# A change to a kernel

A Trainium2 kernel in raw Bass. Each change is traced through the code before it is run; then its result is given, and at the end why.

## The inputs

From the reference program:

~~~python
D_MODEL = 1024
BATCH = 1
SEQ = 512
DEPTH = 1
DEC_BATCH = 1
DEC_SEQ = 32
PAST_LEN = 512
CHUNK = 64
HEAD_DIM = 64
A_HEADS = 8
A_KV = 2
A_GROUP = A_HEADS // A_KV
WINDOW = 128
WIN_CHUNKS = WINDOW // CHUNK
BAND = (WIN_CHUNKS + 1) * CHUNK
B_HEADS = 8
B_KV = 2
B_GROUP = B_HEADS // B_KV
IDX_HEADS = 8
IDX_DIM = 64
TOPK_MAX = 256
Q_BLOCK = 128
N_BUCKETS = 32
MAX_DIST = 128
PLE_DIM = 256
N_GROUPS = 4
EXP_PER_GROUP = 8
N_EXPERTS = N_GROUPS * EXP_PER_GROUP
TOP_K_IN_GROUP = 2
D_EXPERT = 512
MOE_BLOCK = 128
EPS = 1e-6
ATTN_SCALE = HEAD_DIM ** -0.5
IDX_SCALE = IDX_DIM ** -0.5
IDX_HEAD_SCALE = IDX_HEADS ** -0.5
A_Q_W = A_HEADS * HEAD_DIM
A_KV_W = A_KV * HEAD_DIM
B_Q_W = B_HEADS * HEAD_DIM
B_KV_W = B_KV * HEAD_DIM
IDX_Q_W = IDX_HEADS * IDX_DIM
IN_WIDTHS = (A_Q_W, A_KV_W, A_KV_W, B_Q_W, B_KV_W, B_KV_W, IDX_Q_W, IDX_DIM, IDX_HEADS, D_MODEL, D_MODEL)
IN_SPLITS = tuple(int(v) for v in np.cumsum(IN_WIDTHS)[:-1])
IN_W = int(sum(IN_WIDTHS))
~~~

The reference program's inputs, by name, type and shape:

~~~text
x_prompt: float32 [1, 512, 1024]
x_sample: float32 [1, 32, 1024]
cache_win_k: float32 [1, 1, 128, 2, 64]
cache_win_v: float32 [1, 1, 128, 2, 64]
cache_k: float32 [1, 1, 512, 2, 64]
cache_v: float32 [1, 1, 512, 2, 64]
cache_idx_k: float32 [1, 1, 512, 64]
p_prompt: float32 [1, 1, 512, 256]
p_sample: float32 [1, 1, 32, 256]
rel_bias: float32 [32, 16]
g_attn: float32 [1, 1024]
w_in: float32 [1, 1024, 4168]
attn_sink: float32 [1, 8]
w_branch_a: float32 [1, 512, 1024]
w_branch_b: float32 [1, 512, 1024]
w_out: float32 [1, 1024, 1024]
g_ffn: float32 [1, 1024]
w_group: float32 [1, 1024, 4]
b_group: float32 [1, 4]
w_router: float32 [1, 1024, 32]
b_router: float32 [1, 32]
w_up: float32 [1, 32, 1024, 512]
w_gate: float32 [1, 32, 1024, 512]
w_down: float32 [1, 32, 512, 1024]
g_ple: float32 [1, 1024]
w_ple_gate: float32 [1, 1024, 1024]
w_ple: float32 [1, 256, 1024]
g_final: float32 [1024]
~~~

## The kernel

This version passes the check below. Parts that the changes do not touch are left out, as marked.

~~~python
from contextlib import ExitStack
import math
import numpy as np
import concourse.bass as bass
from concourse import mybir
F32 = mybir.dt.float32
BF16 = mybir.dt.bfloat16
F32R = mybir.dt.float32r
I32 = mybir.dt.int32
U32 = mybir.dt.uint32
ALU = mybir.AluOpType
ACT = mybir.ActivationFunctionType
AX = mybir.AxisListType.X
P = 128
D = 1024
KD = D // P
NP = 512
NS = 32
NT = NP + NS
# ... lines 20 to 24 left out
PAST = 512
CHUNK = 64
HD = 64
HEADS = 8
KV = 2
HG = HEADS // KV
WIN = 128
TOPK_P = min(256, NP // 4)
TOPK_S = min(256, (PAST + NS) // 4)
# ... lines 34 to 36 left out
TW = 256
PLE = 256
GROUPS, PER = 4, 8
EXPERTS = GROUPS * PER
DE = 512
QW = 256
CHUNKS = 2 * D // QW
EPS = 1e-6
BIG = -1e37
OUT = -3.0e38
TAKEN = -3.4e38
IW_SCALE = HEADS ** -0.5 * HD ** -0.5
BLK = 64
MAIN = EXPERTS * BLK
OVER = 2 * NT // BLK
COLS = EXPERTS + OVER
PLACES = 3
PAIRS = EXPERTS // 2
# ... lines 55 to 61 stand in the diff
C_QA, C_KVA, C_QB, C_KVB, C_IQ, C_IK, C_GA, C_GB = 0, 512, 768, 1280, 1536, 2048, 2120, 3144
IKW = HD + HEADS
INPUTS = ['x_prompt', 'x_sample', 'cache_win_k', 'cache_win_v', 'cache_k', 'cache_v', 'cache_idx_k', 'p_prompt',
          'p_sample', 'rel_bias', 'g_attn', 'w_in', 'attn_sink', 'w_branch_a', 'w_branch_b', 'w_out', 'g_ffn',
          'w_group', 'b_group', 'w_router', 'b_router', 'w_up', 'w_gate', 'w_down', 'g_ple', 'w_ple_gate', 'w_ple',
          'g_final']
OUTPUTS = [('y_prompt', (1, NP, D)), ('y_sample', (1, NS, D)),
           ('new_win_k_prompt', (1, 1, WIN, KV, HD)), ('new_win_v_prompt', (1, 1, WIN, KV, HD)),
           ('new_k_prompt', (1, 1, NP, KV, HD)), ('new_v_prompt', (1, 1, NP, KV, HD)),
           ('new_idx_k_prompt', (1, 1, NP, HD)),
           ('new_win_k_sample', (1, 1, NS, KV, HD)), ('new_win_v_sample', (1, 1, NS, KV, HD)),
           ('new_k_sample', (1, 1, NS, KV, HD)), ('new_v_sample', (1, 1, NS, KV, HD)),
# ... lines 74 to 86 left out
        self.slot, self.fill, self.by, self.out, self.before = slot, fill, by, out, before
def ring(uses, slots):
    said, done, order = {}, {}, []
    for n, (name, by) in enumerate(uses):
        done[by] = done.get(by, 0) + 1
        before = (order[n - slots].by, order[n - slots].out) if n >= slots else None
        said[name] = Use(n % slots, n + 1, by, done[by], before)
        order.append(said[name])
    return said, done
NORMS = [('act', 1), ('dve', 1), ('act', 2), ('act', 3), ('act', 4)]
BLOCKS = [1, 2, 3, 's']
# ... lines 98 to 104 stand in the diff
    [('table', 'dve')] + [(('ikw', t), 'dve') for t in range(TILES)]
    + [(('kv', t), 'act') for t in range(TILES)], 2)
UNITS, GROUP_OF, GROUP_UNITS, SET_OF, SET_LAST = [], [], [], [], []
for _br in 'ab':
    for _b in ([0, 1, 2, 3, 's'] if _br == 'a' else [3, 2, 's', 1, 0]):
        GROUP_UNITS.append([])
        for _j in range(KV if _b == 's' else HEADS):
# ... lines 112 to 129 left out
def unit_keys(br, b):
    if b == 's':
        return WIN + NS if br == 'a' else PAST + NS
# ... lines 133 to 153 left out
def _program(nc, A, ctx):
    free_from = [(nc.sbuf_base + 31) // 32 * 32]
    twins = {}
    def twin(v, stage, lo, hi):
        t = nc.alloc_sbuf_tensor_at(name=f"{v.name}_{stage}_{lo}", shape=[P, hi - lo], dtype=F32R,
# ... lines 159 to 167 left out
        at = v.offset - v.offset // v.ap[0][0] * v.ap[0][0]
        for lo, hi, t in twins[(v.tensor.name, stage)]:
# ... lines 170 to 172 left out
    def sem(name):
        return ctx.enter_context(nc.semaphore(name))
# ... lines 175 to 180 left out
    before = sb("before", [P, P], BF16)
    onesb = sb("onesb", [P, P], BF16)
    gains = sb("gains", [P, 3, KD])
# ... lines 184 to 186 left out
    sink_in = sb("sink_in", [P, HEADS])
    stat = sb("stat", [P, 4, 10, HEADS])
# ... lines 189 to 195 left out
    for lo, hi in ((0, 24), (24, 32.5), (32.5, 56.5), (56.5, 65), (70.5, 78.5), (80, 97), (97.25, 114.25), (114.25, 139.25)):
        twin(arena, "merge", int(lo * 256), int(hi * 256))
    for lo, hi in ((0, 16), (16, 32), (32.5, 48.5), (48.5, 56.5), (68.5, 73), (80, 97), (97.25, 114.25)):
        twin(arena, "front", int(lo * 256), int(hi * 256))
    for lo, hi in ((0, 32.5), (80, 112), (131.25, 139.25)):
        twin(arena, "gate", int(lo * 256), int(hi * 256))
    def at(kb, dims, dt=F32):
        n = int(np.prod(dims)) * (2 if dt == BF16 else 4) // 4
        lo = int(kb * 256)
# ... lines 205 to 216 left out
    toep_a = at(32.5, [HEADS, TW + 4])
    toep_b = at(40.625, [HEADS, NP])
    toep_sa = at(56.75, [KV, WIN + NS + 4])
    toep_sb = at(58.125, [KV, PAST + NS])
    kaT = at(76.5, [NP + WIN + NS])
    kbT = at(64, [NP + PAST + NS])
    ikT = at(68.5, [NP + PAST + NS])
    ik_hi = at(48.5, [NP + PAST + NS])
    msk = at(73, [P + 256 + 384 + 512 + PAST + NS], BF16)
    MSK = {0: (0, P), 1: (P, 256), 2: (P + 256, 384), 3: (P + 640, 512), 's': (P + 1152, PAST + NS)}
    qx = at(80, [HEADS, NT])
    qb = at(97.25, [HEADS, NT])
# ... lines 229 to 231 left out
    score = hb[:, 0:3 * (PAST + NS)].rearrange("p (b n) -> p b n", b=3)
    rl = hb[:, 2304:2304 + 3 * (PAST + NS)].rearrange("p (b n) -> p b n", b=3)
    pT_sb = [hb[:, 2048 * k:2048 * (k + 1)].rearrange("p (h b s n) -> p h b s n", h=KV, b=4, s=2) for k in range(2)]
    pT_s = [hb[:, 2048 * k:2048 * k + KV * 5 * P].rearrange("p (h b n) -> p h b n", h=KV, b=5) for k in range(2)]
    pr = [at(131.25 + 2.125 * k, [PAST + NS]) for k in range(3)] + [hb[:, 4 * D:4 * D + PAST + NS]]
    pr += [at(109.75 + 2.125 * k, [PAST + NS]) for k in range(2)]
    inv_of = at(105.75, [HEADS, P])
# ... lines 239 to 244 left out
    score_s = xf[:, :, :].rearrange("p t n -> p (t n)")[:, KD * NT:KD * NT + PAST + NS]
    def block_score(b):
        if b == 's':
            return NS, PAST + NS, score_s[0:NS, :]
        return P, P * (b + 1), score[:, BLOCKS.index(b), 0:P * (b + 1)]
# ... lines 250 to 278 left out
        lo, hi = pool
# ... lines 280 to 321 left out
    ot_nov, ot_end, ot_d, ot_zero = (over_rt([EXPERTS]) for _ in range(4))
# ... lines 323 to 341 left out
    def wide(slot):
        return ps[:, 2 * slot:2 * slot + 2, :].rearrange("p b n -> p (b n)")
# ... lines 344 to 350 left out
    def banks(w, lo=0, hi=P):
        return w[lo:hi].rearrange("p (a n) -> p a n", a=2)[:, :, 0:HALF]
    ys = nc.dram_tensor("expert_rows", [4 * NT, D // 2], F32, kind="Internal").ap()
# ... lines 354 to 360 stand in the diff
    toep_moved = sem("toep_moved")
    consts_ready = sem("consts_ready")
    q_high, ik_high = sem("q_high"), sem("ik_high")
    f_high, f_split, sw_high, sw_split = (sem(n) for n in ["f_high", "f_split", "sw_high", "sw_split"])
    wide_full, wide_out = sem("wide_full"), {'dve': sem("wide_out_dve"), 'act': sem("wide_out_act")}
# ... lines 366 to 371 left out
    masks_ready, toep_ready = sem("masks_ready"), sem("toep_ready")
# ... lines 373 to 416 left out
    def _(sp):
        def load(dst, src, s):
            sp.dma_start(dst, src).then_inc(s, 16)
# ... lines 420 to 427 stand in the diff
        load(slab_ikw, w_in[:, :, C_IK:C_IK + IKW], slab_in['ikw'])
        load(slab_kvb, w_in[:, :, C_KVB:C_KVB + 256], slab_in['kvb'])
        for by, count in (NORMS[1], NORMS[-1]):
# ... lines 431 to 437 left out
        load(w_rt[:, :, 0:GROUPS], A['w_group'][0].rearrange("(p c) n -> p c n", c=KD), consts_in)
        load(w_rt[:, :, GROUPS:], A['w_router'][0].rearrange("(p c) n -> p c n", c=KD), consts_in)
        load(b_rt[:, 0:GROUPS], A['b_group'].to_broadcast([P, GROUPS]), consts_in)
# ... lines 441 to 446 stand in the diff
        load(slab_kva, w_in[:, :, C_KVA:C_KVA + 256], slab_in['kva'])
        sp.wait_ge(wide_full, WIDE[('iq', 3)].fill)
        load(slab[0], w_in[:, :, C_QB:C_QB + 512], slab_in['qb'])
        sp.wait_ge(narrow_full, NARROW[('kv', 4)].fill)
        load(slab[1], w_in[:, :, C_QA:C_QA + 512], slab_in['qa'])
        sp.wait_ge(toep_moved, 16)
        for br, dst in ((0, toep_a[:, :, 0:TW]), (1, toep_b[:, :, NP - TW:NP])):
            load(dst, bass.AP(tensor=toep_d.tensor, offset=toep_d[HEADS * br].offset + P,
                              ap=[[DIST - 1, P], [P * DIST, HEADS], [1, TW]]), toep_moved)
        for hh in range(HG):
            for br, dst in ((0, toep_sa[:, :, 0:WIN + NS]), (1, toep_sb[:, :, PAST - WIN:PAST + NS])):
                load(dst[32 * hh:32 * hh + NS],
                     bass.AP(tensor=toep_d.tensor, offset=toep_d[HEADS * br + hh].offset + P,
                             ap=[[DIST - 1, NS], [HG * P * DIST, KV], [1, WIN + NS]]), toep_moved)
        def load_chunk(q):
            k, col = q % 2, q % 4 * QW
            load(c_gate[k], w_in[:, :, (C_GA, C_GB)[q // 4] + col:(C_GA, C_GB)[q // 4] + col + QW], chunk_in[k])
            for g in range(KV):
                load(c_br[k][g * HD:(g + 1) * HD], A[('w_branch_a', 'w_branch_b')[q // 4]][0].rearrange(
                    "(g h d) n -> g d h n", g=KV, h=HG)[g][:, :, col:col + QW], chunk_in[k])
        sp.wait_ge(wide_full, WIDE[('qa', 3)].fill)
# ... lines 468 to 559 left out
        for i, t in enumerate(LAST_ORDER[:-1]):
# ... lines 561 to 570 left out
    def _(pool):
        n = [0]
        def link(ins):
            n[0] += 1
            ins.then_inc(pool_step, 1)
            pool.wait_ge(pool_step, n[0])
        link(pool.memset(ident[:, :], 0.0))
        link(pool.affine_select(out=ident[:, :], in_=ident[:, :], compare_op=ALU.not_equal, fill=1.0, base=0,
                                pattern=[[-1, P]], channel_multiplier=1))
        link(pool.memset(onesb[:, :], 1.0))
        link(pool.tensor_copy(identb[:, :], ident[:, :]))
        link(pool.affine_select(out=before[:, :], in_=onesb[:, :], compare_op=ALU.is_gt, fill=0.0, base=0,
                                pattern=[[1, P]], channel_multiplier=-1))
        link(pool.memset(nrm[:, 30:31], 1.0))
        pool.affine_select(out=nrm[:, 30:31], in_=nrm[:, 30:31], compare_op=ALU.is_ge, fill=0.0, base=-HEADS,
# ... lines 586 to 606 left out
        def query_weights_low(first, s, dst):
            for m in range(4):
                pool.wait_ge(sw_high, first + m)
# ... lines 610 to 615 stand in the diff
            store(A[nm + '_sample'][0, 0].rearrange("s k d -> s (k d)"), kv_b[0:NS, 4, c:c + P])
        for nm, c in (('new_win_k', 0), ('new_win_v', P)):
            store(A[nm + '_prompt'][0, 0].rearrange("s k d -> s (k d)"), kv_a[:, 3, c:c + P])
# ... lines 619 to 626 stand in the diff
            n = min(4, j + 1)
            first = j + 1 - n
            pool.wait_ge(inv_step, s + 1)
            if g >= 1:
                pool.wait_ge(inv_full, g)
            pool.tensor_tensor(inv_of[:, first:first + n, :], ident[:, :].unsqueeze(1).to_broadcast([P, n, P]),
                               stat[:, 3, g, first:first + n].unsqueeze(2).to_broadcast([P, n, P]), ALU.mult)\
# ... lines 634 to 660 left out
        pool.sem_inc(rt_consts, 1)
# ... lines 662 to 683 left out
        with pool.If(n_over > 0):
            with pool.Fori(0, n_over) as k:
                pool.wait_ge(ov['index'], k + 1)
                pool.sem_inc(ov['seen'], 1)
                gather(xs[0][0:BLK], gather_now[0:BLK], ov['xs_in'])
                pool.wait_ge(ov['ye_ready'], k + 1)
                pool.sem_inc(ov['seen'], 1)
                scatter(ye[0], scatter_now, ov['stored'])
                pool.wait_ge(ov['stored'], k * 16 + 16)
                pool.sem_inc(ov['free'], 1)
    @block.tensor
    def _(pe):
# ... lines 696 to 712 left out
        for _ in range(24):
            pe.matmul(ps[:, 7, 0:P], ident[:, :], ident[:, :], start=True, stop=True)
        for t in range(TILES):
            w = wide(open_slot(WIDE, ('xT', t), wide_out)).rearrange("p (c t) -> p c t", c=KD)
# ... lines 717 to 720 left out
            mm.then_inc(wide_full, 1)
# ... lines 722 to 726 left out
        pe.wait_ge(wide_out['dve'], WIDE[('xT', 4)].out)
        slot = open_slot(WIDE, ('iq', 0), wide_out)
        project(slot, lambda c: slab[0][:, c, 0:P], P, None, 0).then_inc(wide_full, 1)
# ... lines 730 to 733 left out
        def index_queries(m):
            w = wide(open_slot(WIDE, ('iq', m), wide_out))
# ... lines 736 to 746 left out
            mm.then_inc(wide_full, 1)
        pe.wait_ge(sw_high, 3)
        index_queries(1)
        w = wide(open_slot(WIDE, ('ikT', 'p'), wide_out))
# ... lines 751 to 753 left out
        mm.then_inc(wide_full, 1)
        index_queries(2)
        w = wide(open_slot(WIDE, ('ikT', 's'), wide_out))
# ... lines 757 to 759 left out
        pe.transpose(w[:, PAST:PAST + NS], ik_n[0:NS, 4, :], ident[0:NS, 0:NS]).then_inc(wide_full, 1)
        index_queries(3)
        pe.wait_ge(wide_out['dve'], WIDE[('iq', 3)].out)
        for b in BLOCKS:
            for h in range(KV if b == 's' else HEADS):
                w = wide(open_slot(WIDE, ('dots', b, h), wide_out))
                for i, keys in enumerate((ik_hi, ikT)):
                    if b == 's':
                        for hh in range(HG):
                            for lo, hi in ((0, PAST), (PAST, PAST + NS)):
                                mm = pe.matmul(w[32 * hh:32 * hh + NS, lo:hi],
                                               rounded(qx[:, HG * h + hh, NP:NT], "front").bitcast(F32),
                                               rounded(keys[:, NP + lo:NP + hi], "front").bitcast(F32), start=i == 0, stop=i == 1)
                    else:
                        mm = pe.matmul(w[:, 0:P * (b + 1)], rounded(qx[:, h, tok(b)], "front"),
                                       rounded(keys[:, 0:P * (b + 1)], "front"), start=i == 0, stop=i == 1)
                mm.then_inc(wide_full, 1)
        pe.wait_ge(f_split, KD)
        def sample_sums():
            w = wide(open_slot(WIDE, 'sums', wide_out))
            pe.wait_ge(relu_used, 3 * HEADS + KV)
            for lo, hi in ((0, PAST), (PAST, PAST + NS)):
                mm = pe.matmul(w[0:NS, lo:hi], ident_s, score_s[:, lo:hi], start=True, stop=True)
            mm.then_inc(wide_full, 1)
        pe.wait_ge(sw_split, 5)
        for t in range(TILES):
            slot = open_slot(NARROW, ('kv', t), narrow_out)
            for c in range(KD):
                for k, (st, mv) in enumerate(((hT_f, kv_hi2), (hT_f, kv_lo2), (hT_lo, kv_hi2))):
# ... lines 789 to 794 left out
        for br, kv_n in (('b', kv_b), ('a', kv_a)):
            w = wide(open_slot(WIDE, ('k' + br + 'T', 'p'), wide_out))
            for t in range(4):
                mm = pe.transpose(w[:, t * P:(t + 1) * P], kv_n[:, t, 0:P], ident[:, :])
            mm.then_inc(wide_full, 1)
            w = wide(open_slot(WIDE, ('k' + br + 'T', 's'), wide_out))
            past = PAST if br == 'b' else WIN
            for t in range(past // P):
                pe.transpose(w[:, t * P:(t + 1) * P], cb_k[:, t, :] if br == 'b' else ca_k, ident[:, :])
            pe.transpose(w[:, past:past + NS], kv_n[0:NS, 4, 0:P], ident[0:NS, 0:NS]).then_inc(wide_full, 1)
        for n, (q, s, dst) in enumerate((('qb', slab[0], qb), ('qa', slab[1], qx))):
            for m in range(4):
                w = wide(open_slot(WIDE, (q, m), wide_out))
                pe.wait_ge(sw_split, 6 + 4 * n + m)
                for c in range(KD):
                    hi, lo = q_hi(dst, m, c // 4)[:, c % 4, :], s[:, c, m * P:(m + 1) * P]
                    for k, (st, mv) in enumerate(((hi, hT_f), (hi, hT_lo), (lo, hT_f))):
# ... lines 812 to 815 left out
                mm.then_inc(wide_full, 1)
        for by in ('dve', 'act'):
            pe.wait_ge(wide_out[by], WIDE_DONE[by])
            pe.wait_ge(narrow_out[by], NARROW_DONE[by])
        def scores_of_two(u):
            br, b, j = UNITS[u]
            for v in (u, u + 1):
# ... lines 823 to 829 stand in the diff
            q, kT = (qx, kaT) if br == 'a' else (qb, kbT)
            two = [scores_at(u), scores_at(u + 1)]
            last = [None, None]
            for lo in range(0, n, 512):
                hi = min(n, lo + 512)
                for hh in range(HG if b == 's' else 1):
                    for g in range(KV):
                        d = slice(g * HD, (g + 1) * HD)
                        if b == 's':
                            last[g] = pe.matmul(two[g][32 * hh:32 * hh + NS, lo:hi], q[d, hh, NP:NT],
# ... lines 840 to 844 left out
            for g in range(KV):
                if br == 'b':
                    m0, _ = MSK[b]
                    for lo in range(0, n, 512):
                        hi = min(n, lo + 512)
                        last[g] = pe.matmul(two[g][:, lo:hi], identb[:, :], msk[:, m0 + lo:m0 + hi], start=False, stop=True)
# ... lines 851 to 870 left out
        def weigh(u):
# ... lines 872 to 878 left out
            for k in range(tiles):
                m = min(P, n - k * P)
                for h in range(KV):
# ... lines 882 to 890 left out
        def spread(g):
# ... lines 892 to 895 left out
            for h in range(KV):
                mm = pe.matmul(ps[h * HD:(h + 1) * HD, 6 + (g + 1) % 2, 0:units // KV * P], ones, inv_of[:, h:units:KV, :],
# ... lines 898 to 909 left out
        def first_gate(w, hi, lo, cols):
            for c in range(KD):
                for k, mv in enumerate((hT_f, hT_lo)):
# ... lines 913 to 921 left out
        def three(w, hi, lo, cols, x_hi, x_lo, planes):
            for c in range(planes):
                for k, (st, mv) in enumerate(((hi, x_hi), (hi, x_lo), (lo, x_hi))):
# ... lines 925 to 949 left out
        def out_quarter(w, t, q):
            for m in range(KD):
                if t == 0 and q == 0:
                    pe.wait_ge(m_split, m + 1)
                for k, (st, mv) in enumerate(((mT_hi, w_o_hi[q]), (mT_hi, w_o[q]), (mT, w_o_hi[q]))):
# ... lines 955 to 1054 left out
        def rows_turned(k, lo=0, hi=KD):
# ... lines 1056 to 1164 left out
        def project_p(t):
            w = wide(open_slot(LAST, ('pp', t), last_out))
            for c in range(2):
                if t == 0:
                    pe.wait_ge(ple_split, c + 2)
                for half in range(2):
                    cols = slice(half * 512, (half + 1) * 512)
                    for k, (st, mv) in enumerate(((pT_hi, w_pl_hi), (pT_hi, w_pl), (pT, w_pl_hi))):
# ... lines 1173 to 1175 left out
        def project_p_sample():
            w = wide(open_slot(LAST, ('pp', 4), last_out))
            for c in range(2):
                for k, part in enumerate((w_pl_hi, w_pl)):
# ... lines 1180 to 1191 left out
        def gate_part(w, t, c, half):
            cols = slice(half * 512, (half + 1) * 512)
            for k, (st, mv) in enumerate(((h3_hi[t % 2], w_pg_hi), (h3_hi[t % 2], w_pg), (h3_lo[t % 2], w_pg_hi))):
# ... lines 1195 to 1232 left out
    def _(act):
        def close(plan, name, full):
            u = plan[name]
            act.wait_ge(full, u.fill)
            return u.slot
        act.sem_inc(ye_free, 2)
# ... lines 1239 to 1245 stand in the diff
            act.wait_ge(rstd_ready, 1 if t < 3 else 2)
            r = ROWS[t]
            act.activation(xf[0:r, t, :], x_nat[0:r, t, :], ACT.Copy, scale=nrm[0:r, t:t + 1]).then_inc(xn_ready['act'], 1)
        def high(dst, src, stage="merge"):
            return act.activation(rounded(dst, stage), src, ACT.Copy)
        act.wait_ge(wide_out['dve'], WIDE[('xT', 4)].out)
# ... lines 1252 to 1258 left out
        def index_queries(m):
            w = wide(close(WIDE, ('iq', m), wide_full))
            for k in range(2):
                lo = k * HD
                ins = act.activation(rounded(by_half(qx[lo:lo + HD, 2 * m + k, :]), "front"), banks(w, lo, lo + HD), ACT.Copy)
            ins.then_inc(q_high, 1)
        def index_keys(part, lo, cols):
            w = wide(close(WIDE, ('ikT', part), wide_full))
            act.activation(rounded(ik_hi[:, lo:lo + cols], "front"), w[:, 0:cols], ACT.Copy).then_inc(ik_high, 1)
# ... lines 1268 to 1271 left out
        index_keys('s', NP, PAST + NS)
# ... lines 1273 to 1281 left out
        for b in BLOCKS:
            for h in range(KV if b == 's' else HEADS):
                w = wide(close(WIDE, ('dots', b, h), wide_full))
                if n >= 3:
                    act.wait_ge(relu_used, n - 2)
                rows, keys = (P, PAST + NS) if b == 's' else (P, P * (b + 1))
                act.activation(rl[0:rows, n % 3, 0:keys], w[0:rows, 0:keys], ACT.Relu).then_inc(wide_out['act'], 1)
                n += 1
        act.wait_ge(slab_in['qb'], 16)
        query_weights_high(slab[0], qb)
        for t in range(TILES):
# ... lines 1293 to 1298 stand in the diff
            w = wide(close(WIDE, ('k' + br + 'T', 's'), wide_full))
            act.activation(dst[:, NP:NP + past + NS], w[:, 0:past + NS], ACT.Copy).then_inc(wide_out['act'], 1)
        act.wait_ge(slab_in['qa'], 16)
        query_weights_high(slab[1], qx)
        for q, dst in (('qb', qb), ('qa', qx)):
            for m in range(4):
                w = wide(close(WIDE, (q, m), wide_full))
                for s in range(2):
                    h = 2 * m + s
                    g = h // HG
                    ins = act.activation(by_half(dst[g * HD:(g + 1) * HD, h % HG, :]), banks(w, s * HD, (s + 1) * HD),
                                         ACT.Copy, scale=-HD ** -0.5)
                ins.then_inc(wide_out['act'], 1)
        def copy_turned(u):
            br, b, j = UNITS[u]
            k2, tiles = SET_OF[u] % 2, unit_keys(br, b) // P
            act.wait_ge(pt_full, u + 1)
            if SET_OF[u] >= 2:
                act.wait_ge(pv_done, SET_OF[u] - 1)
            act.activation(pT_sb[k2][:, j % 2, 0:tiles, j // 2 % 2, :],
# ... lines 1319 to 1324 stand in the diff
            v = pr[u % len(pr)][:, 0:keys + (br == 'a')]
            act.activation(v, v, ACT.Exp, bias=stat[:, 0, g, j:j + 1], scale=-1.0,
                           accum_out=stat[:, 1, g, j:j + 1]).then_inc(exp_done, 1)
            if u >= LAG and COPIES[u - LAG] == 'act':
                copy_turned(u - LAG)
            if u in (12, 20):
                act.wait_ge(chunk_in[0], 48)
                half = slice((u - 12) // 2, (u - 12) // 2 + KD // 2)
                ins = high(c_gate_hi[0][:, half], c_gate[0][:, half])
                if u == 20:
                    ins.then_inc(chunk_high, 2)
# ... lines 1336 to 1349 left out
        def gate(q, j):
            n = 2 * q + j
            w = wide(close(LATE, ('g' + 'ab'[q // 4], n % KD), late_full))
# ... lines 1353 to 1395 left out
        def scale(i):
            t, r = ROUTE[i], ROWS[ROUTE[i]]
            act.wait_ge(rows_rstd, i + 1)
            act.activation(xf[0:r, t, :], x_nat[0:r, t, :], ACT.Copy, scale=nrm[0:r, 5 + t:6 + t]).then_inc(xf_ready, 1)
            act.wait_ge(xf_ready, i + 1)
            act.dma_start(xn_d[tok(t)], xf[0:r, t, :]).then_inc(sample_stored if t == TILES - 1 else xn_stored, 16)
        def turn_copied(i, slot):
# ... lines 1403 to 1410 left out
            act.activation(turned_in[t][:, :, 0:r], wide(slot).rearrange("p (c t) -> p c t", c=KD)[:, :, 0:r], ACT.Copy)\
# ... lines 1412 to 1431 left out
        def pair(p, first=False):
            for s in range(2):
# ... lines 1434 to 1438 left out
                act.activation(ye[s], ps[:, 6 + s, :], ACT.Copy).then_inc(ye_free, 1)
# ... lines 1440 to 1446 left out
        for s in range(2):
            act.wait_ge(gate_done, s + 1)
            act.activation(hid[s], ps[:, (1, 0)[s], 0:256], ACT.Silu).then_inc(sil_done, 1)
            if s == 1:
                act.wait_ge(turn_full, TILES + 2)
                act.activation(rounded(pT_hi, "gate"), ps[:, 1:3, :], ACT.Copy).then_inc(turn_out, 1)
                act.wait_ge(turn_full, TILES + 3)
                act.activation(pT[:, :, NP:NT], ps[:, 4, 256:256 + 2 * NS].rearrange("p (c t) -> p c t", c=2), ACT.Copy)\
# ... lines 1455 to 1457 left out
            act.activation(ye[s], ps[:, 6 + s, :], ACT.Copy).then_inc(ye_free, 1)
        act.wait_ge(slots_ready, 1)
        n_over = act.value_load(over_i[0:1, OVER:OVER + 1], min_val=0, max_val=OVER)
        with act.If(n_over > 0):
            with act.Fori(0, n_over) as k:
# ... lines 1463 to 1467 left out
                act.activation(ye[0], ps[:, 6, :], ACT.Copy).then_inc(ov['ye_ready'], 1)
        def project_p(t):
            w = wide(close(LAST, ('pp', t), last_full))
            if t < TILES - 1:
                ins = act.activation(xf[:, t, :], w, ACT.Copy)
            else:
                ins = act.activation(pp_s, w[:, 0:QW], ACT.Copy)
            ins.then_inc(last_out['act'], 1)
        def gate_weights_high(c):
            act.wait_ge(w_pg_in[c // (KD // 2)], 16)
            act.activation(rounded(w_pg_hi[:, c, :], "gate"), w_pg[:, c, :], ACT.Copy, scale=gains[:, 2, c:c + 1])\
# ... lines 1479 to 1485 left out
        def third_high(t):
            if t >= 2:
                act.wait_ge(last_full, LAST[('gate', t - 2)].fill)
            w = wide(close(LAST, ('h3T', t), last_full)).rearrange("p (c t) -> p c t", c=KD)
            act.activation(rounded(h3_hi[t % 2], "gate"), w, ACT.Copy).then_inc(h3_high, 1)
        def squash(t):
            w = wide(close(LAST, ('gate', t), last_full))
            i = LAST_ORDER.index(t)
            act.wait_ge(x3_rstd, (1, 1, 2, 2, 3)[i])
            if t < TILES - 1:
                ins = act.activation(sgl[t], w, ACT.Sigmoid, scale=nrm[:, 10 + i:11 + i])
            else:
                ins = act.activation(sgl[t][:, 0:QW], w[:, 0:QW], ACT.Sigmoid, scale=nrm[:, 15:16])
            ins.then_inc(last_out['act'], 1)
# ... lines 1500 to 1544 left out
    def _(dve):
        n = [0]
        def link(ins):
            n[0] += 1
            ins.then_inc(dve_step, 1)
            dve.wait_ge(dve_step, n[0])
        def close(plan, name, full):
            u = plan[name]
            dve.wait_ge(full, u.fill)
            return u.slot
        def rstd(r, col, done=None, n=1):
# ... lines 1556 to 1560 left out
            for k in range(3):
# ... lines 1562 to 1566 left out
                ins = dve.scalar_tensor_tensor(y if k < 2 else v, z, 1.5, y, ALU.subtract, ALU.mult)
                if k == 2 and done is not None:
                    ins.then_inc(done, 1)
                else:
                    link(ins)
            return v
        def turned(w, r, t, g):
            return dve.tensor_tensor(hT[:, :, t * P:t * P + r], w.rearrange("p (c t) -> p c t", c=KD)[:, :, 0:r],
                                     gains[:, g, :].unsqueeze(2).to_broadcast([P, KD, r]), ALU.mult)
        dve.memset(nrm[:, 43:44], 0.0)
        dve.memset(nrm[:, 11:12], 1.0)
        dve.memset(nrm[:, 4:5], 1.0).then_inc(nrm_set, 1)
        dve.wait_ge(squares, 3)
        rstd(P, 0, rstd_ready, 3)
        dve.wait_ge(rstd_ready, 1)
# ... lines 1582 to 1588 stand in the diff
        close(NARROW, 'table', narrow_full)
        dve.tensor_copy(tab[0:16, :], ps[0:16, 6, 0:DIST]).then_inc(narrow_out['dve'], 1)
        dve.wait_ge(narrow_out['dve'], NARROW['table'].out)
        link(dve.tensor_tensor(nrm[0:16, 31:32], tab[0:16, 0:1], nrm[0:16, 30:31], ALU.mult))
        dve.tensor_scalar(tab[0:16, :], tab[0:16, :], nrm[0:16, 31:32], -1.0, ALU.subtract, ALU.mult).then_inc(tabp_ready, 1)
        dve.memset(msk, 0.0)
        def index_queries(m):
            w = wide(close(WIDE, ('iq', m), wide_full))
            dve.wait_ge(q_high, m + 1)
            for k in range(2):
                h, lo, other = 2 * m + k, k * HD, (1 - k) * HD
                ins = dve.tensor_tensor(rounded(by_half(qx[other:other + HD, h, :]), "front"), banks(w, lo, lo + HD),
                                        rounded(by_half(qx[lo:lo + HD, h, :]), "front").bitcast(F32), ALU.subtract)
            ins.then_inc(wide_out['dve'], 1)
        def index_keys(i, part, lo, cols):
            w = wide(close(WIDE, ('ikT', part), wide_full))
            dve.wait_ge(ik_high, i + 1)
            dve.tensor_tensor(rounded(ikT[:, lo:lo + cols], "front"), w[:, 0:cols],
                              rounded(ik_hi[:, lo:lo + cols], "front").bitcast(F32), ALU.subtract).then_inc(wide_out['dve'], 1)
        index_queries(0)
        for t in range(TILES):
            r = ROWS[t]
            slot = close(NARROW, ('ikw', t), narrow_full)
            src = ps[0:r, 6 + slot, :]
            dve.tensor_copy(ik_n[0:r, t, :].rearrange("p (a n) -> p a n", a=2),
                            src[:, 0:HD].unsqueeze(1).to_broadcast([r, 2, HD]))
# ... lines 1615 to 1618 left out
        index_keys(1, 's', NP, PAST + NS)
        index_queries(3)
        dve.wait_ge(narrow_out['dve'], NARROW_DONE['dve'])
        for hh in range(HG):
            dve.tensor_copy(nrm[32 * hh:32 * hh + NS, 24:24 + KV], iw_n[0:NS, 4, hh:HEADS:HG])
        link(dve.tensor_reduce(ident_s, ident[:, :].rearrange("p (a n) -> p n a", a=HG), AX, ALU.add))
        k = 0
        for b in BLOCKS:
            rows, keys, sc = (P, PAST + NS, score_s) if b == 's' else block_score(b)
            for h in range(KV if b == 's' else HEADS):
                dve.wait_ge(wide_out['act'], WIDE[('dots', b, h)].out)
                a, wt = rl[0:rows, k % 3, 0:keys], (nrm[:, 24 + h:25 + h] if b == 's' else iw_n[:, b, h:h + 1])
                if h == 0:
                    dve.scalar_tensor_tensor(sc, a, wt, nrm[0:rows, 43:44].to_broadcast([rows, keys]), ALU.mult, ALU.add)\
                        .then_inc(relu_used, 1)
                else:
                    dve.scalar_tensor_tensor(sc, a, wt, sc, ALU.mult, ALU.add).then_inc(relu_used, 1)
                k += 1
                dve.wait_ge(relu_used, k)
            if b != 's':
                link(dve.memset(sc[0:CHUNK, keys - CHUNK:keys], OUT))
        dve.wait_ge(consts_in, 16 * CONSTS)
        dve.tensor_tensor(w_rt[:, :, :], w_rt[:, :, :], gains[:, 1, :].unsqueeze(2).to_broadcast([P, KD, GROUPS + EXPERTS]),
                          ALU.mult).then_inc(router_ready, 1)
        link(dve.memset(msk[0:CHUNK, CHUNK:P], -BIG))
        dve.sem_inc(masks_ready, 1)
        top = nrm[:, 16:24]
        def next_eight(b):
            rows, _, sc = block_score(b)
            link(dve.max(top[0:rows], sc))
        def take_eight(b):
            rows, _, sc = block_score(b)
            link(dve.match_replace(sc, top[0:rows], sc, TAKEN))
# ... lines 1652 to 1658 stand in the diff
            for _ in range(SELECT_FIRST if b == 's' else TOPK_P // 8):
# ... lines 1660 to 1677 stand in the diff
        def row_max(u):
            br, b, j = UNITS[u]
            g, keys = GROUP_OF[u], unit_keys(br, b)
            n = keys + (br == 'a')
            hd = j % 2 * HG + j // 2
            if br == 'a':
                bias = toep_sa[:, j, 0:n] if b == 's' else toep_a[:, hd, TW - keys:TW + 1]
            else:
                bias = toep_sb[:, j, :] if b == 's' else toep_b[:, hd, NP - keys:NP]
# ... lines 1687 to 1689 left out
            if br == 'a' and b == 's':
                link(dve.memset(scores_at(u)[:, keys:n], 0.0))
            dve.tensor_tensor_reduce(pr[u % len(pr)][:, 0:n], scores_at(u)[:, 0:n], bias, 1.0, -OUT, ALU.add, ALU.min,
                                     stat[:, 0, g, j:j + 1]).then_inc(max_ready, 1)
        def copy_turned(u):
            br, b, j = UNITS[u]
            keys = unit_keys(br, b)
            dve.wait_ge(pt_full, u + 1)
            w = ps[:, 4:6, :].rearrange("p b n -> p (b n)")
            off = 0 if keys > 512 else 512 * (u % 2)
            full, rest = keys // P * P, keys % P
# ... lines 1701 to 1703 left out
            if b != 's':
                ins = dve.tensor_copy(pT_sb[k2][:, j % 2, 0:full // P, j // 2 % 2, :], src)
            else:
                dve.tensor_copy(pT_s[k2][:, j, 0:full // P, :], src)
                ins = dve.tensor_copy(pT_s[k2][0:rest, j, full // P, :], w[0:rest, off + full:off + full + P])
            ins.then_inc(pt_out['dve'], 1)
# ... lines 1710 to 1714 left out
        def copy_outputs(g):
            br, b, _ = UNITS[GROUP_UNITS[g][0]]
            o = oT[br == 'b']
            dve.wait_ge(pv_done, SET_OF[GROUP_UNITS[g][-1]] + 1)
            n = P if b == 's' else 4 * P
            out, inv = (ps[:, 6 + k % 2, 0:n].rearrange("p (h n) -> p h n", h=HG) for k in (g, g + 1))
            v = o[:, :, NP:NT] if b == 's' else o[:, :, tok(b)]
# ... lines 1722 to 1727 stand in the diff
                row_max(u + 1)
            if 1 <= u <= len(UNITS) and u - 1 == SET_LAST[SET_OF[u - 1]]:
                invert(u - 1)
# ... lines 1731 to 1735 left out
            if u == SELECT_AT[-1] + 1:
                mask('s')
# ... lines 1738 to 1742 left out
        def chunk_lows(q):
            k = q % 2
            for part, (v, hi) in enumerate(((c_gate[k], c_gate_hi[k]), (c_br[k], c_br_hi[k]))):
                dve.wait_ge(chunk_high, 2 * q + part + 1)
                low(v, hi).then_inc(chunk_split, 1)
        def merge(q, j):
            br, m = 'ab'[q // 4], (2 * q + j) % KD
            v = sg[m % 2]
            w = wide(close(LATE, ('b' + br, m), late_full))
# ... lines 1752 to 1790 left out
        def add_rows(i, slot):
# ... lines 1792 to 1796 left out
            else:
                for q in range(4):
                    ins = dve.tensor_copy(xf[0:NS, t, q * QW:(q + 1) * QW], w[32 * q:32 * q + NS, 0:QW])
                link(ins)
# ... lines 1801 to 1811 left out
        def choose(i):
# ... lines 1813 to 1820 left out
            link(dve.match_replace(free, gm, lg[:, 0:8 + GROUPS], TAKEN))
            link(dve.tensor_scalar(pen, free[:, 8:], TAKEN, BIG, ALU.not_equal, ALU.mult))
            link(dve.tensor_tensor(el[:, 0:EXPERTS].rearrange("p (g e) -> p g e", g=GROUPS),
                                   lg[:, 8 + GROUPS:].rearrange("p (g e) -> p g e", g=GROUPS),
                                   pen.unsqueeze(2).to_broadcast([r, GROUPS, PER]), ALU.add))
            link(dve.max(top[:, 7:15], el[:, 0:EXPERTS]))
            link(dve.match_replace(t2, top[:, 1:9], el, TAKEN))
            dve.tensor_scalar(picks[0:r, t, :], t2[:, 0:EXPERTS], TAKEN, None, ALU.is_equal).then_inc(picks_ready, 1)
            link(dve.match_replace(t1, top[:, 0:8], el, TAKEN))
            link(dve.tensor_scalar(pick[0:r, t, 0, :], t1[:, 0:EXPERTS], TAKEN, None, ALU.is_equal))
            link(dve.scalar_tensor_tensor(pick[0:r, t, 1, :], t2[:, 0:EXPERTS], TAKEN, pick[0:r, t, 0, :], ALU.is_equal,
                                          ALU.subtract))
        def place(i):
# ... lines 1834 to 1841 left out
            for k in range(2):
                ins = dve.tensor_scalar(place_hot[0:r, i % 2, k, :], rt_place[0:r], rt_pos[0:r, t, k:k + 1],
                                        rt_mark[0:r, t, k:k + 1], ALU.is_equal, ALU.mult)
            ins.then_inc(place_ready, 1)
# ... lines 1846 to 1870 left out
        for h in range(2):
            ins = dve.tensor_scalar(gather_of[h * BLK:(h + 1) * BLK, 0:PAIRS].bitcast(I32), rt_ti[0:BLK, h:EXPERTS:2],
                                    1, None, ALU.arith_shift_right)
        ins.then_inc(index_ready, 1)
        for h in range(2):
            ins = dve.tensor_scalar(scatter_of[h * BLK:(h + 1) * BLK, 0:EXPERTS].bitcast(I32), w, 2.0, float(h - 2),
                                    ALU.mult, ALU.add)
        ins.then_inc(index_ready, 1)
# ... lines 1879 to 1941 left out
        def after(ins):
            made[0] += 1
            ins.then_inc(ov['step'], 1)
            dve.wait_ge(ov['step'], made[0])
        with dve.If(n_over > 0):
# ... lines 1947 to 1978 left out
            dve.sem_inc(ov['table'], 1)
# ... lines 1980 to 1995 left out
        def third_rstd(i, n):
            dve.wait_ge(x3_squares, i + n)
            v = rstd(P, 10 + i, None, n)
            if i == 0:
                for q in range(4):
                    ins = dve.tensor_copy(nrm[32 * q:32 * q + NS, 15:16], v[0:NS, 1:2])
                ins.then_inc(x3_rstd, 1)
            else:
                dve.sem_inc(x3_rstd, 1)
        def third_low(t):
# ... lines 2006 to 2009 left out
            dve.sem_inc(last_out['dve'], 1)
# ... lines 2011 to 2018 left out
        def fourth(t):
# ... lines 2020 to 2023 left out
            else:
                link(dve.tensor_tensor(sgl[t][:, 0:QW], sgl[t][:, 0:QW], pp_s, ALU.mult))
                for q in range(4):
                    ins = dve.tensor_copy(yo[t][0:NS, q * QW:(q + 1) * QW], sgl[t][32 * q:32 * q + NS, 0:QW])
# ... lines 2028 to 2079 left out
    arrays, A = {}, {}
# ... lines 2081 to 2083 left out
        A[name] = nc.dram_tensor(f"in_{name}", a.shape, mybir.dt.from_np(a.dtype), kind="ExternalInput").ap()
# ... lines 2085 to 2088 left out
        A[name] = nc.dram_tensor(f"out_{name}", shape, F32, kind="ExternalOutput").ap()
# ... lines 2090 to 2092 left out
~~~

## The check

Each version is built for the chip and then run in the instruction-level simulator with its race detector on. The run must end, and the outputs must be finite and agree with the reference within bounds. A version can fail by a data race, a semaphore race, a deadlock, NaN or inf, wrong values, a read of memory that it has not written, or a refusal by the build. The simulator fills memory that was never written with NaN and refuses most reads of bytes that still belong to an earlier tile. The race detector takes semaphore waits and drains, with what follows from them, as order. Queue order serves between TensorE's matmuls and transposes, except in the row-tile case below; on another engine it does not order a compute instruction's write after an earlier compute instruction's read, whatever the distance. It also counts as data races, when nothing orders them, two engines on one PSUM bank and 32-partition quadrant, reads included; two matmuls from different row tiles of one tiling mode into one bank and quadrant; and two Pool instructions in which different Q7 cores both read or both write the same 16 partitions, the cores being counted from each operand's start partition. A wait on an engine's compute instruction covers its earlier compute instructions. Most reads of SBUF or PSUM bytes last written under another tensor's name are refused, padding included.

## Change 1, to the kernel above

~~~diff
--- before.py
+++ after.py
@@ -55,7 +55,7 @@
 BODY = 3
 BODIES = (PAIRS - 1) // BODY
 assert BODIES * BODY == PAIRS - 1 and 2 * BODY % PLACES == 0
-CONSTS = 6
+CONSTS = 8
 SLICES = 4
 LOGITS_BANK = [6, 7, 6, 2, 4]
 RANKS_BANK, RANKS = [3, 3, 3, 6, 6], 64
@@ -98,7 +98,7 @@
 WIDE, WIDE_DONE = ring(
     [(('xT', t), 'dve') for t in range(TILES)] + [(('iq', 0), 'dve'), (('iq', 1), 'dve'), (('ikT', 'p'), 'dve')]
     + [(('iq', 2), 'dve'), (('ikT', 's'), 'dve'), (('iq', 3), 'dve')]
-    + [(('dots', b, h), 'act') for b in BLOCKS for h in range(KV if b == 's' else HEADS)] + [('sums', 'dve')]
+    + [(('dots', b, h), 'act') for b in BLOCKS for h in range(KV if b == 's' else HEADS)] + [('sums', 'act')]
     + [(('kbT', s), 'act') for s in 'ps'] + [(('kaT', s), 'act') for s in 'ps']
     + [(('qb', m), 'act') for m in range(4)] + [(('qa', m), 'act') for m in range(4)], 3)
 NARROW, NARROW_DONE = ring(
@@ -354,7 +354,7 @@
     xn_d = nc.dram_tensor("normed_rows", [NT, D], F32, kind="Internal").ap()
     toep_d = nc.dram_tensor("toeplitz", [16, P, DIST], F32, kind="Internal").ap()
     x_in = [sem(f"x_in{t}") for t in range(TILES)]
-    consts_in, gains_in = sem("consts_in"), sem("gains_in")
+    consts_in, selected = sem("consts_in"), sem("selected")
     table_in = sem("table_in")
     slab_in = {n: sem(f"slab_in_{n}") for n in ['iq', 'ikw', 'kvb', 'qb', 'kva', 'qa']}
     cache_in = sem("cache_in")
@@ -420,8 +420,9 @@
         for t in range(4):
             load(x_nat[:, t, :], A['x_prompt'][0, t * P:(t + 1) * P, :], x_in[t])
         load(x_nat[0:NS, 4, :], A['x_sample'][0], x_in[4])
-        for n, g in enumerate(['g_attn', 'g_ffn', 'g_ple']):
-            load(gains[:, n, :], A[g][0].rearrange("(p c) -> p c", c=KD), gains_in)
+        def load_gain(n, s):
+            load(gains[:, n, :], A[('g_attn', 'g_ffn', 'g_ple')[n]][0].rearrange("(p c) -> p c", c=KD), s)
+        load_gain(0, x_in[4])
         load(onehot[0:BUCKETS, :], A['bucket_of_distance'], table_in)
         load(relb[0:BUCKETS, :], A['rel_bias'], table_in)
         load(slab[0], w_in[:, :, C_IQ:C_IQ + 512], slab_in['iq'])
@@ -441,6 +442,8 @@
         load(b_rt[:, GROUPS:], A['b_router'].to_broadcast([P, EXPERTS]), consts_in)
         load(g_fin[:, :], A['g_final'].unsqueeze(0).to_broadcast([P, D]), consts_in)
         load(sink_in[:, :], A['attn_sink'].to_broadcast([P, HEADS]), consts_in)
+        load_gain(1, consts_in)
+        load_gain(2, consts_in)
         sp.wait_ge(tabp_ready, 1)
         load(toep_d, tab[0:16, :].unsqueeze(1).to_broadcast([16, P, DIST]), toep_moved)
         sp.wait_ge(narrow_full, NARROW[('ikw', 4)].fill)
@@ -610,6 +613,12 @@
                 low(s[:, 0:4, m * P:(m + 1) * P], q_hi(dst, m, 0), "front")
                 low(s[:, 4:8, m * P:(m + 1) * P], q_hi(dst, m, 1), "front").then_inc(sw_split, 1)
         query_weights_low(6, slab[0], qb)
+        def mask(b):
+            _, keys, sc = block_score(b)
+            m0, _ = MSK[b]
+            pool.wait_ge(selected, b)
+            pool.tensor_scalar(msk[:, m0:m0 + keys], sc, TAKEN, -BIG, ALU.is_gt, ALU.mult).then_inc(masks_ready, 1)
+        mask(1)
         pool.wait_ge(narrow_out['act'], NARROW[('kv', 4)].out)
         for nm, c in (('new_k', 0), ('new_v', P)):
             store(A[nm + '_prompt'][0, 0].rearrange("(t s) k d -> s t (k d)", s=P), kv_b[:, 0:4, c:c + P])
@@ -619,8 +628,20 @@
             store(A[nm + '_sample'][0, 0].rearrange("s k d -> s (k d)"), kv_a[0:NS, 4, c:c + P])
         link(pool.memset(toep_b[:, :, 0:NP - TW], 0.0))
         link(pool.memset(toep_sb[:, :, 0:PAST - WIN], 0.0))
+        mask(2)
+        pool.wait_ge(toep_moved, 16 + 16 * 10)
+        pool.wait_ge(consts_in, 16 * CONSTS)
+        pool.wait_ge(masks_ready, 3)
+        link(pool.memset(toep_a[0:CHUNK, :, TW - CHUNK:TW], -BIG))
+        link(pool.memset(toep_a[CHUNK:P, :, 0:CHUNK], -BIG))
+        link(pool.tensor_scalar(toep_a[:, :, TW:TW + 1], sink_in[:, :].unsqueeze(2), -1.0, None, ALU.mult))
+        for hh in range(HG):
+            link(pool.tensor_scalar(toep_sa[32 * hh:32 * hh + NS, :, WIN + NS:WIN + NS + 1],
+                                    sink_in[32 * hh:32 * hh + NS, hh:HEADS:HG].unsqueeze(2), -1.0, None, ALU.mult))
+        pool.sem_inc(toep_ready, 1)
         link(pool.memset(ones, 1.0))
         query_weights_low(10, slab[1], qx)
+        mask(3)
         def spread_inverse(s):
             u = SET_LAST[s]
             g, j = GROUP_OF[u], UNITS[u][2]
@@ -823,7 +844,7 @@
                 if banks_before(v) is not None:
                     pe.wait_ge(max_ready, banks_before(v) + 1)
             if u == 0:
-                pe.wait_ge(toep_ready, 1)
+                pe.wait_ge(toep_ready, 2)
             if br == 'b' and j == 0:
                 pe.wait_ge(masks_ready, [0, 1, 2, 3, 's'].index(b) + 1)
             n = unit_keys(br, b)
@@ -1239,7 +1260,7 @@
         act.sem_inc(ov['free'], 1)
         act.wait_ge(nrm_set, 1)
         for t in range(TILES):
-            act.wait_ge(x_in[t], 16)
+            act.wait_ge(x_in[t], 16 if t < 4 else 32)
             r = ROWS[t]
             act.activation(xf[0:r, t, :], x_nat[0:r, t, :], ACT.Square, accum_out=nrm[0:r, t:t + 1]).then_inc(squares, 1)
         for t in (0, 2, 3, 4):
@@ -1293,6 +1314,9 @@
             slot, r = close(NARROW, ('kv', t), narrow_full), ROWS[t]
             act.activation(kv_b[0:r, t, :], ps[0:r, 6 + slot, 256:512], ACT.Copy)
             act.activation(kv_a[0:r, t, :], ps[0:r, 6 + slot, 0:256], ACT.Copy).then_inc(narrow_out['act'], 1)
+            if t == 1:
+                w = wide(close(WIDE, 'sums', wide_full))
+                act.activation(score_s[0:NS, :], w[0:NS, 0:PAST + NS], ACT.Copy).then_inc(wide_out['act'], 1)
         for br, dst, past in (('b', kbT, PAST), ('a', kaT, WIN)):
             w = wide(close(WIDE, ('k' + br + 'T', 'p'), wide_full))
             act.activation(dst[:, 0:NP], w[:, 0:NP], ACT.Copy).then_inc(wide_out['act'], 1)
@@ -1319,6 +1343,7 @@
                            ps[:, 4 + u % 2, 0:tiles * P].rearrange("p (k n) -> p k n", n=P), ACT.Copy)\
                 .then_inc(pt_out['act'], 1)
         act.wait_ge(consts_in, 16 * CONSTS)
+        act.wait_ge(masks_ready, 4)
         for u, (br, b, j) in enumerate(UNITS):
             g, keys = GROUP_OF[u], unit_keys(br, b)
             act.wait_ge(max_ready, u + 1)
@@ -1582,7 +1607,7 @@
         dve.tensor_scalar(xf[:, 1, :], x_nat[:, 1, :], nrm[:, 1:2], None, ALU.mult).then_inc(xn_ready['dve'], 1)
         dve.wait_ge(squares, TILES)
         rstd(P, 3, rstd_ready, 2)
-        dve.wait_ge(gains_in, 48)
+        dve.wait_ge(x_in[4], 32)
         for t in range(TILES):
             turned(wide(close(WIDE, ('xT', t), wide_full)), ROWS[t], t, 0).then_inc(wide_out['dve'], 1)
         dve.wait_ge(consts_ready, 1)
@@ -1652,7 +1677,7 @@
         def mask(b):
             rows, keys, sc = block_score(b)
             m0, _ = MSK[b]
-            for lo in range(0, P, 32) if b == 's' else (0,):
+            for lo in range(0, P, 32):
                 ins = dve.tensor_scalar(msk[lo:lo + rows, m0:m0 + keys], sc, TAKEN, -BIG, ALU.not_equal, ALU.mult)
             ins.then_inc(masks_ready, 1)
         for b in BLOCKS:
@@ -1660,18 +1685,9 @@
                 next_eight(b)
                 take_eight(b)
             if b != 's':
-                mask(b)
-            if b == 1:
-                w = wide(close(WIDE, 'sums', wide_full))
-                dve.tensor_copy(score_s[0:NS, :], w[0:NS, 0:PAST + NS]).then_inc(wide_out['dve'], 1)
-                dve.wait_ge(wide_out['dve'], WIDE['sums'].out)
-        dve.wait_ge(toep_moved, 16 + 16 * 10)
-        dve.memset(toep_a[0:CHUNK, :, TW - CHUNK:TW], -BIG)
-        dve.memset(toep_a[CHUNK:P, :, 0:CHUNK], -BIG)
-        dve.tensor_scalar(toep_a[:, :, TW:TW + 1], sink_in[:, :].unsqueeze(2), -1.0, None, ALU.mult)
-        for hh in range(HG):
-            dve.tensor_scalar(toep_sa[32 * hh:32 * hh + NS, :, WIN + NS:WIN + NS + 1],
-                              sink_in[32 * hh:32 * hh + NS, hh:HEADS:HG].unsqueeze(2), -1.0, None, ALU.mult)
+                dve.sem_inc(selected, 1)
+            if b == 3:
+                dve.wait_ge(wide_out['act'], WIDE['sums'].out)
         dve.wait_ge(wide_out['act'], WIDE_DONE['act'])
         dve.memset(ps[:, 0:4, P:P + 1], 0.0)
         dve.memset(ps[:, 0:4, 2 * P:2 * P + 1], 0.0).then_inc(toep_ready, 1)
@@ -1722,6 +1738,7 @@
             link(dve.tensor_copy(v, out))
             dve.wait_ge(inv_full, g + 1)
             dve.tensor_tensor(v, v, inv, ALU.mult).then_inc(ot_out, 1)
+        dve.wait_ge(toep_ready, 2)
         row_max(0)
         for u in range(len(UNITS) + WEIGH + 1):
             if u + 1 < len(UNITS):
~~~

### Trace

1. The hunks, in order.
- `CONSTS` goes 6 → 8.
- `('sums', 'dve')` becomes `('sums', 'act')` in the `WIDE` ring.
- `gains_in` goes and `selected` appears.
- SP: gain 0 signals `x_in[4]`; gains 1 and 2 signal `consts_in`.
- Pool: a new `mask(b)` for blocks 1, 2, 3 reads `score`, writes `msk`, waits `selected` and increments `masks_ready`. Pool also takes the edits of `toep_a` and `toep_sa` and one increment of `toep_ready`.
- PE waits for `toep_ready` 2.
- ACT waits 32 on `x_in[4]`, copies `sums` into `score_s` after `kv` tile 1, and waits for `masks_ready` 4 before the exponentials.
- DVE waits `x_in[4]` 32, keeps only `mask('s')`, increments `selected`, waits for ACT's `sums`, loses the toeplitz block, and waits for `toep_ready` 2 before `row_max(0)`.

2. Constants. Loads on `consts_in` are two of `w_rt`, two of `b_rt`, `g_fin` and `sink_in`, which makes six, plus two gains: 8, so 128. DVE reads `gains[:, 1, :]` for `w_rt` after `dve.wait_ge(consts_in, 16 * CONSTS)`. ACT's `gains[:, 2, c:c + 1]` comes after its own `consts_in` wait ahead of the unit loop. Both see all eight loads.

3. `x_in[4]` now carries two DMAs. Can a wait pass on a mixture? The Trainium skill's DMA page warns that engine completions of two DMAs in flight add up on a shared semaphore, so 16 would prove nothing. The printed waits are ACT's `16 if t < 4 else 32` and DVE's 32. The full total means both landed. DVE uses gain 0 in `turned(..., 0)` only after that wait.

4. Ring counts. `dots` has 8+8+8+2 = 26 uses by ACT, so `sums` has `out` = 27 on ACT, `kbT` p is 28, and `WIDE_DONE['dve']` drops by one. ACT issues the dots copies, then `sums` in the `kv` loop, then `kbT`: increments 27 and 28 come in that order. The user three places after `sums` is `kaT` p, whose `open_slot` waits on the engine that the ring gives, now ACT. The wait of PE on both engines' `WIDE_DONE` follows the constants.

5. Can ACT's wait for `sums` at t == 1 lock? PE fills it in `sample_sums`, after `relu_used` 26. All 26 relus are issued by ACT before this loop, and DVE's accumulation needs nothing from later ACT work. `kv` 0 and 1 are already released at that point, so PE can reach `kv` 2 and 3 through the two narrow slots. `kv` 4 needs `kv` 2, which ACT copies only after `sums`. The call to `sample_sums` is in the left-out lines; a call after tile 4 would lock, any earlier place does not. Nothing printed shows a late call, and the function being defined ahead of the loop fits a call inside it.

6. `score_s`. DVE wrote it and incremented `relu_used`; PE waited 26 and read; ACT waits `wide_full` of `sums`, then writes rows 0:32. DVE's next access is `next_eight('s')`, after `dve.wait_ge(wide_out['act'], WIDE['sums'].out)` in the b == 3 trip. `BLOCKS` is [1, 2, 3, 's'], so that wait precedes the 's' trip. The ACT read of the two wide banks ends before DVE's `memset(ps[:, 0:4, ...])`, which waits for `WIDE_DONE['act']`.

7. Pool `mask`. DVE increments `selected` after `link(dve.match_replace(...))`, whose wait proves completion; `sem_inc` alone would not. Values 1, 2, 3 match blocks 1, 2, 3. The earlier `dve.memset(msk, 0.0)` is covered by the same completion. Ranges: block 1 is 128:384, block 2 is 384:768, block 3 is 768:1280, all inside 1824 columns. Meanwhile DVE writes another block's score plane or `score_s`.

8. Is the new comparison the same value? Taken entries equal `TAKEN` = -3.4e38 and give 0; all others, `OUT` = -3.0e38 included, are greater and give 1e37. That equals the `not_equal` result. The operands are SBUF fp32 in and bf16 out, with immediates; no PSUM is touched by Pool.

9. Count of `masks_ready`. DVE adds 1 before any `selected`; Pool makes 2, 3, 4; `mask('s')` makes 5. Could DVE's 's' increment stand in for a Pool one? ACT waits for 4 before the first `Exp`. `mask('s')` sits in the unit loop after `SELECT_AT[-1]`. That value is left out, but DVE's `invert` and `copy_turned` in earlier trips depend on exponentials through `exp_done` and `pt_full`. `mask('s')` therefore stands behind ACT's wait, provided its trip is later than the first such dependency. Pool's wait for 3 is met by DVE 1 and its own two, since 's' also lies behind `toep_ready` 2.

10. Does `mask(3)` still read `score` when `pT_sb[0]`, `hb[0:2048]`, overwrites it (score is `hb[0:1632]`)? ACT's copy comes after its wait for 4. DVE's copy waits `pt_full`, which follows an `Exp`, which follows the same wait. `row_max` may run early, but writes `pr`: the arena at 131.25, 109.75 and `hb[4096:4640]`, none in `hb[0:1632]`. Closed by `act.wait_ge(masks_ready, 4)`.

11. Toeplitz edits on Pool. `toep_moved` gets 16 for `toep_d`, 2 loads, then 4*2 loads: 11 loads, 176, equal to the wait. `sink_in` is covered by 128 on `consts_in`. Shapes: `toep_a[:, :, 256:257]` is [128, 8, 1] against the same; `toep_sa[32hh.., :, 160:161]` is [32, 2, 1] against `sink_in[.., hh:8:4]`. The start partitions 64, 32 and 96 differ from 0, and the GPSIMD page warns that consecutive Pool instructions do not order the Q7 cores. `pool.wait_ge(masks_ready, 3)` finishes `mask(2)` and every later one is linked.
The other masks have neighbours `memset` on all partitions from 0, `low` and `inv_of` from 0, so each core stays on its own 16 partitions.

12. `toep_ready`. Two increments, DVE 1 and Pool 1; both waits ask for 2, so neither order matters. DVE's `row_max` reads `toep_*` after it, and PE's u == 0 wait also covers the DVE PSUM memset. Removing DVE's `toep_moved` wait leaves no early reader: its next toeplitz read is `row_max(0)`, and the Pool increment carries that order.

13. Cycle check. Pool's `query_weights_low(10, ...)` now stands behind `selected` 2, `toep_moved` 176 and `consts_in`. `toep_moved` needs SP past `narrow_full` of `kv` 4 and `tabp_ready`. PE reaches `kv` 4 with `sw_split` 5, before `qb`. DVE reaches `selected` 1, 2, 3 without `sums` or `qa`, then waits for `sums`, then for `WIDE_DONE['act']`, which needs `qa`, hence Pool's low parts. Of what DVE gives, Pool by then needs `selected` 2, already given. `mask(3)` needs 3, given before DVE's long waits. ACT's wait for 4 comes after its last `qa` copy, and Pool's part needs nothing of ACT after `query_weights_high(slab[1], qx)`. No cycle.

14. Weighing. No certain fault was found. The riskiest new access is Pool's read of `score` for block 3 beside the later `pT_sb` writes, closed by `act.wait_ge(masks_ready, 4)`. The residual risks are the unseen place of `sample_sums` and an unseen partial wait on `x_in[4]`. The forecast is a pass.

Verdict before the run: it passes the check (chance of passing: 83 in 100).

### Result

The version passed the check. It also gave the right result on a Trainium2 chip.

## Why change 1 passed

A near version failed with a data race:

~~~text
RaceCondition: Serialization hazard (Pool instruction with Q7 core 4 writing SBUF partitions 64-79 then Pool instruction with Q7 core 0 writing SBUF partitions 64-79): the earlier instruction is Pool instruction #47 and engine Pool is only synchronized with Pool instructions through #46 when the current instruction issues; two Q7 cores both reading, or both writing, the same 16 SBUF partitions at the same time can corrupt data and hang the Pool engine (seen on trn2 hardware). Make the Pool engine wait for the earlier instruction's completion before it issues the current one.
Earlier instruction:
[cut]
~~~

From that version to this one:

~~~diff
--- before.py
+++ after.py
@@ -632,11 +632,12 @@
         pool.wait_ge(toep_moved, 16 + 16 * 10)
         pool.wait_ge(consts_in, 16 * CONSTS)
-        pool.memset(toep_a[0:CHUNK, :, TW - CHUNK:TW], -BIG)
-        pool.memset(toep_a[CHUNK:P, :, 0:CHUNK], -BIG)
-        pool.tensor_scalar(toep_a[:, :, TW:TW + 1], sink_in[:, :].unsqueeze(2), -1.0, None, ALU.mult)
+        pool.wait_ge(masks_ready, 3)
+        link(pool.memset(toep_a[0:CHUNK, :, TW - CHUNK:TW], -BIG))
+        link(pool.memset(toep_a[CHUNK:P, :, 0:CHUNK], -BIG))
+        link(pool.tensor_scalar(toep_a[:, :, TW:TW + 1], sink_in[:, :].unsqueeze(2), -1.0, None, ALU.mult))
         for hh in range(HG):
-            ins = pool.tensor_scalar(toep_sa[32 * hh:32 * hh + NS, :, WIN + NS:WIN + NS + 1],
-                                     sink_in[32 * hh:32 * hh + NS, hh:HEADS:HG].unsqueeze(2), -1.0, None, ALU.mult)
-        ins.then_inc(toep_ready, 1)
+            link(pool.tensor_scalar(toep_sa[32 * hh:32 * hh + NS, :, WIN + NS:WIN + NS + 1],
+                                    sink_in[32 * hh:32 * hh + NS, hh:HEADS:HG].unsqueeze(2), -1.0, None, ALU.mult))
+        pool.sem_inc(toep_ready, 1)
         link(pool.memset(ones, 1.0))
         query_weights_low(10, slab[1], qx)
~~~

The easiest place to break is the toeplitz block moved to Pool, where operands start at different partitions. Settled rule, restated in part by the message: two Q7 cores must not both write the same 16 partitions without a wait or an explicit drain between the instructions, and cores are counted from the operand's start.

`mask(2)` writes `msk` from partition 0, so core 4 writes 64-79. `pool.memset(toep_a[CHUNK:P, :, 0:CHUNK], -BIG)` starts at 64, so core 0 writes 64-79. The memset of `toep_a[0:CHUNK, ...]` ends at partition 63 and cannot be the earlier party. `mask(2)` signals only `masks_ready`, and the near version had no Pool wait on it. The message names no code line, but it says that Pool is synchronized through #46. The last completed link before the toeplitz edits is that of the `toep_sb` memset, directly ahead of `mask(2)`, so #47 is `mask(2)`.

The passing version adds `pool.wait_ge(masks_ready, 3)`: one DVE increment plus `mask(1)` and `mask(2)`. The increment of `mask('s')` cannot stand in, since it comes after `dve.wait_ge(toep_ready, 2)`. `link` then makes Pool wait after each edit, which separates the start-64 memset from the full-height `tensor_scalar` and the `toep_sa` pieces at 0, 32, 64 and 96. The plain `pool.sem_inc(toep_ready, 1)` is sound because every edit is already complete. Before the change DVE did these edits, with no Q7 cores involved.

The trace in hindsight. The forecast was right, and step 11 decided it: it names `pool.wait_ge(masks_ready, 3)` as finishing `mask(2)` and the links as ordering the edits. The 11 loads giving 176, the 26 relus, the mask columns ending at 1280 of 1824 and the `masks_ready` values recount correctly.

Step 5 rested on a guess about where `sample_sums` is called; the pass shows that place does not deadlock. Step 9 rested on the unseen value of `SELECT_AT`, and step 11 on the unseen body of `low`, for which no hazard was reported. The doubt over a partial wait on `x_in[4]`, raised in step 14, produced no fault in the simulator, and the chip result was right.

To carry over. When elementwise work moves from DVE to Pool, compare the start partition of each operand with those of the Pool instructions before and after it, and find a completed wait or an explicit drain between any two in which different Q7 cores both read or both write the same 16 partitions.
